# A change to a kernel

A Trainium2 kernel in raw Bass. Each change is traced through the code before it is run; then its result is given, and at the end why.

## The inputs

From the reference program:

~~~python
D_MODEL = 1024
BATCH = 1
SEQ = 512
DEPTH = 2
DEC_BATCH = 1
DEC_SEQ = 32
PAST_LEN = 1024
CHUNK = 64
HEAD_DIM = 64
A_HEADS = D_MODEL // 256
A_V_DIM = 2 * HEAD_DIM
A_WIDTH = A_HEADS * A_V_DIM
R_HEADS = D_MODEL // 256
R_KEY_DIM = HEAD_DIM
R_V_DIM = HEAD_DIM
R_WIDTH = R_HEADS * R_V_DIM
C_WIDTH = D_MODEL // 4
CONV_WIDTH = 31
MIX_WIDTH = A_WIDTH + R_WIDTH + C_WIDTH
_IN_COLS = [A_HEADS * 2 * HEAD_DIM, A_HEADS * 2 * HEAD_DIM, A_WIDTH,
            R_HEADS * R_KEY_DIM, R_HEADS * R_KEY_DIM, R_WIDTH, R_WIDTH, 2 * C_WIDTH]
IN_WIDTH = sum(_IN_COLS)
IN_SPLITS = [sum(_IN_COLS[:i + 1]) for i in range(len(_IN_COLS) - 1)]
N_BUCKETS = 32
MAX_DISTANCE = 128
Q_BLOCK = 128
ROPE_BASE = 10000.0
N_EXPERTS = 16
N_GROUPS = 4
EXPERTS_PER_GROUP = N_EXPERTS // N_GROUPS
TOP_K = 2
D_EXPERT = 512
PLE_DIM = 256
ALPHA = (2 * DEPTH) ** 0.25
BETA = (8 * DEPTH) ** -0.25
LN_EPS = 1e-5
NEG_INF = -1e30
kernel_name = "hybrid_streaming_encoder_step"
~~~

The reference program's inputs, by name, type and shape:

~~~text
x_prompt: float32 [1, 512, 1024]
x_sample: float32 [1, 32, 1024]
p_prompt: float32 [2, 1, 512, 256]
p_sample: float32 [2, 1, 32, 256]
cache_k: float32 [2, 1, 1024, 4, 128]
cache_v: float32 [2, 1, 1024, 4, 128]
state_ret: float32 [2, 1, 4, 64, 64]
state_conv: float32 [2, 1, 30, 256]
ln_emb_g: float32 [1024]
ln_emb_b: float32 [1024]
rel_bias: float32 [32, 4]
w_router: float32 [1024, 16]
b_router: float32 [16]
w_in: float32 [2, 1024, 3072]
lam_q1: float32 [2, 64]
lam_k1: float32 [2, 64]
lam_q2: float32 [2, 64]
lam_k2: float32 [2, 64]
subln_g: float32 [2, 128]
dw_w: float32 [2, 31, 256]
dw_b: float32 [2, 256]
conv_ln_g: float32 [2, 256]
conv_ln_b: float32 [2, 256]
w_out: float32 [2, 1024, 1024]
ln1_g: float32 [2, 1024]
ln1_b: float32 [2, 1024]
w_exp_gate: float32 [2, 16, 1024, 512]
w_exp_up: float32 [2, 16, 1024, 512]
w_exp_down: float32 [2, 16, 512, 1024]
ln2_g: float32 [2, 1024]
ln2_b: float32 [2, 1024]
w_ple_gate: float32 [2, 1024, 1024]
b_ple_gate: float32 [2, 1024]
w_ple_proj: float32 [2, 256, 1024]
~~~

## The kernel

This version passes the check below. Parts that the changes do not touch are left out, as marked.

~~~python
from contextlib import ExitStack
import numpy as np
import concourse.bass as bass
from concourse import mybir
F32 = mybir.dt.float32
I32 = mybir.dt.int32
ALU = mybir.AluOpType
ACT = mybir.ActivationFunctionType
X = mybir.AxisListType.X
P = 128
D = 1024
DEPTH = 2
SEQ, DEC = 512, 32
TOK = SEQ + DEC
TILES = 5
PAST = 1024
NKEY = PAST + DEC
H = 4
HD = 64
VD = 128
CW = 31
CH = 256
NE = 16
FF = 512
PLE = 256
KC = D // P
ALPHA = (2 * DEPTH) ** 0.25
EPS = 1e-5
NEG = -1e30
CHUNK = 64
MAXBLK = (2 * TOK - NE) // P + NE
MINBLK = -(-2 * TOK // P)
UPAD = (CW - 1) + SEQ + (CW - 1) + DEC
UOUT = UPAD - (CW - 1)
USAMP = SEQ + CW - 1
SLOTS = 6
REL0 = PAST + DEC - 1
NREL = 1184
GROUPS = (2, 5, 0, 1, 3, 4)
PIECES = [(g, t, half) for g in (3, 4) for t in range(TILES) for half in range(2)]
ATT_STEPS = 4 * 4 + 3
def pieces(u):
    return PIECES[u:] if u == ATT_STEPS - 1 else PIECES[u:u + 1]
ROWS = [P] * 4 + [DEC]
def span(t):
    return slice(t * P, t * P + ROWS[t])
FEATURE_BLOCKS = {5: (2, 0, 3, 1), 0: (0, 1, 2, 3), 1: (0, 1, 2, 3)}
HALF = TOK // 2
EARLY_PP = 2
def bank_plan():
    keys = []
    keys += [("x0", 0, 0), ("x0", 0, 1)]
    for t in range(TILES):
        keys += [("in", 2, t)] + [("x0", t + 1, a) for a in range(2) if t + 1 < TILES]
# ... lines 55 to 86 left out
WHERE, BANK_USES = bank_plan()
UNITS = [("in", g, k) for g in GROUPS for k in range(2)]
UNITS += [("ck", 0), ("ck", 1), ("cv", 0), ("cv", 1)]
UNITS += [("wo", n, k) for n in range(2) for k in range(2)]
BEFORE_BLOCKS = len(UNITS)
UNITS += [("pg", n, k) for n in range(2) for k in range(2)]
UNIT_AT = {u: (n % SLOTS, n // SLOTS) for n, u in enumerate(UNITS)}
SLOT_USES = len(UNITS) // SLOTS
assert len(UNITS) % SLOTS == 0
BLOCK_UNITS = [("gate", 0), ("gate", 1), ("up", 0), ("up", 1), ("down", 0), ("down", 1)]
BLOCK_SLOT = {u: (BEFORE_BLOCKS + n) % SLOTS for n, u in enumerate(BLOCK_UNITS)}
ROOTS = ["conv"] + [("att", i) for i in range(4)] + ["ret", "samp"]
ROOTS += [("ln1", t) for t in range(TILES)] + [("ln2", t) for t in range(TILES)]
ROOT_AT = {k: n for n, k in enumerate(ROOTS)}
TURNS = [(rows, t) for rows in ("conv", "ret") for t in range(TILES)]
UNITS_ATT = [(i, h) for i in range(4) for h in range(H)]
def constants():
    c = {}
    c["ident"] = np.eye(P, dtype=np.float32)
    c["flip"] = np.stack([np.eye(P)[::-1], np.kron(np.eye(4), np.eye(32)[::-1])], 1).astype(np.float32)
    c["before"] = np.triu(np.ones((P, P)), 1).astype(np.float32)
    rel = np.arange(NREL) - REL0
    n = np.abs(rel)
    nf = np.maximum(n, 1).astype(np.float32)
    large = 8 + (np.log(nf / np.float32(8)) / np.float32(np.log(16.0)) * np.float32(8)).astype(np.int32)
    bucket = np.where(rel > 0, 16, 0) + np.where(n < 8, n, np.minimum(large, 15))
    c["bucket"] = (bucket[None, :] == np.arange(32)[:, None]).astype(np.float32)
    pos = np.zeros((P, TILES))
    for t in range(TILES):
        pos[:, t] = np.arange(P) + (t * P if t < 4 else PAST)
    freq = 1.0 / (np.float32(10000.0) ** np.linspace(0.0, 1.0, 32, dtype=np.float32))
    ang = (pos.astype(np.float32)[:, :, None] * freq.astype(np.float32)).astype(np.float32)
    c["rot"] = np.stack([np.cos(ang.astype(np.float64)), np.sin(ang.astype(np.float64))], 1).astype(np.float32)
    lg = np.log1p(-np.exp2(-5.0 - np.arange(H)))
    i = np.arange(P)
    m = np.zeros((P, 2, 2, P))
    for h in range(H):
        d = i[None, :] - i[:, None]
        m[:, h % 2, h // 2, :] = np.where(d >= 0, np.exp(np.maximum(d, 0) * lg[h]), 0.0) * HD ** -0.5
    c["decay"] = m.astype(np.float32)
    r = np.zeros((P, 4, 4))
    for h in range(H):
        r[:, 0, (h % 2) * 2 + h // 2] = np.exp((i + 1) * lg[h])
        r[:, 1, h] = np.exp((P - 1 - i) * lg[h]) * HD ** -0.5
        r[:DEC, 2, h] = np.exp((DEC - 1 - i[:DEC]) * lg[h]) * HD ** -0.5
        r[HD * (h % 2):HD * (h % 2) + HD, 3, h // 2] = np.exp(P * lg[h])
        r[HD * (h % 2):HD * (h % 2) + HD, 3, 2 + h // 2] = np.exp(DEC * lg[h])
    c["rdec"] = r.astype(np.float32)
    c["lower"] = np.broadcast_to(np.tril(np.ones((NE, NE)), -1), (P, NE, NE)).astype(np.float32)
    c["blockno"] = np.broadcast_to(np.arange(MAXBLK)[:, None], (1, MAXBLK, NE)).astype(np.float32)
    c["first"] = np.broadcast_to(np.array([4, 3, 2, 1.0]), (P, 4)).astype(np.float32)
    v = np.ones((P, TILES))
    v[DEC:, 4] = 0
    c["valid"] = v.astype(np.float32)
    li = np.array([0.8 - 0.6 * np.exp(-0.3 * l) for l in range(DEPTH)])
    c["lam0"] = np.stack([li, 1.0 - li], 1).astype(np.float32)
    return c
def encoder_step(nc, a, o, c):
    ctx = ExitStack()
    with ctx:
        def sb(name, shape, dt=F32):
            return ctx.enter_context(nc.sbuf_tensor(name, list(shape), dt))
        def sem(name):
            return ctx.enter_context(nc.semaphore(name))
        psum = ctx.enter_context(nc.psum_tensor("psum", [P, 8, 512], F32))
        bank = [psum[:, i, :] for i in range(8)]
        ring = sb("ring", [P, SLOTS, 4, 512])
        x = sb("x", [P, TILES, D])
        xT = sb("xT", [P, KC, TOK])
        bias_p = sb("bias_p", [P, H, 512])
        bias_s = sb("bias_s", [P, NKEY])
        region = sb("region", [P, 23730])
        def part(at, *shape):
            n = int(np.prod(shape))
            ap = region[:, at:at + n]
            if len(shape) == 2:
                ap = ap.rearrange("p (a b) -> p a b", a=shape[0])
            elif len(shape) == 3:
                ap = ap.rearrange("p (a b c) -> p a b c", a=shape[0], b=shape[1])
            return ap, at + n
        at = 0
        qT, at = part(at, H, TOK)
        mixT = [qT[:, kc, :] for kc in range(4)] + [xT[:, kc, :] for kc in range(4, KC)]
        kT, at = part(at, H, TOK)
        v_tok, at = part(at, TILES, 512)
        samp0 = at
        rqk, at = part(at, TILES, 512)
        rvg, at = part(at, TILES, 512)
        rqkT, at = part(at, 4, TOK)
        samp1 = at
        conv_at = at
        uT, at = part(at, 2, UPAD)
        cT, at = part(at, 2, UOUT)
        zero_at = at
        pbuf, at = part(at, 3, 2, 512)
        inner = region[:, at - 3072:at - 3072 + 2560].rearrange("p (t h i) -> p t h i", t=TILES, h=4)
        soft0 = at
        pT, at = part(at, 2, 512)
        o_tok, at = part(at, 2, 512)
# ... lines 186 to 188 left out
        c_tok, at = part(at, TILES, CH)
        assert at <= 23730, at
        at = samp0 + TILES * 512
        sp, at = part(at, 2, NKEY)
        spT, at = part(at, 9, P)
        so, at = part(at, 2, P)
        assert at <= samp1
        at = 0
        yg, at = part(at, 2, 2, D)
# ... lines 198 to 200 left out
        lnp, at = part(at, 2, D)
        bple, at = part(at, D)
        wp, at = part(at, 2, D)
        prow, at = part(at, TILES, PLE)
        pleT, at = part(at, 2, TOK)
        plp, at = part(at, TILES, D)
        xe, at = part(at, D)
        xeT, at = part(at, KC, P)
        sg, at = part(at, 512)
        hb, at = part(at, 512)
        hT, at = part(at, 4, P)
        ye, at = part(at, D)
        lgT = region[0:NE, at + 16 * 80:at + 16 * 80 + TOK]
        rt, at = part(at, 24, 80)
        assert at <= 23730, at
        before_tile = rt[:, 19:21, :].rearrange("p a b -> p (a b)")[:, 0:NE * (TILES + 1)]
        at = 2 * D
        b_rows, at = part(at, 3, 512)
        b_rev, at = part(at, H, 512)
        bs_rev, at = part(at, NKEY)
        flip, at = part(at, 2, P)
        boh, at = part(at, NREL)
        relb, at = part(at, H)
        assert at <= zero_at
        zero, _ = part(zero_at, D)
        ident = sb("ident", [P, P])
        before = sb("before", [P, P])
        ones = sb("ones", [P, P])
        rot = sb("rot", [P, 2, TILES, 32])
        decay = sb("decay", [P, 2, 2, P])
        rdec = sb("rdec", [P, 4, 4])
        first = sb("first", [P, 4])
        valid = sb("valid", [P, TILES])
        w_rt = sb("w_rt", [P, KC, NE])
        b_rt = sb("b_rt", [P, NE])
        lamv = sb("lamv", [P, 4, HD])
# ... lines 237 to 247 left out
        crr = sb("conv_rr", [P, TILES])
        st = sb("st", [P, 2, 6])
        mv = sb("mv", [P, TILES, 2])
        ss = sb("ss", [P, TILES, 4])
        lam = sb("lam", [P, 4])
        sq4 = sb("sq4", [P, 4])
        nmax = sb("nmax", [P, 3, 2])
        psm = sb("psm", [P, 3, 2])
        pw = sb("pw", [P, 3, 2])
        idx = sb("idx", [P, 2, TILES], I32)
        gsel = sb("gsel", [P, 2, TILES])
        cumf = sb("cumf", [1, 2])
        ctl = sb("ctl", [1, 2 + MAXBLK], I32)
        XG = nc.dram_tensor("expert_rows", (MAXBLK * P, D), F32)
        BS = nc.dram_tensor("bias_rows", (H, NREL), F32)
        xg, bsd = XG.ap(), BS.ap()
        ygd = xg
        full = [sem(f"bank_full{i}") for i in range(8)]
        free = [sem(f"bank_free{i}") for i in range(8)]
        w_full = [sem(f"slot_full{i}") for i in range(SLOTS)]
        ring_free = sem("ring_free")
        b_full = [sem(f"block_slot_full{i}") for i in range(SLOTS)]
        consts_in = sem("consts_in")
        biasc_in = sem("bias_consts_in")
        emb_in = [sem(f"emb_in{t}") for t in range(TILES)]
        embp_in = sem("embp_in")
        small_in = sem("small_in")
        hw_in = sem("hw_in")
        hw_zero = sem("hw_zero")
        ln1p_in = sem("ln1p_in")
        ln2p_in = sem("ln2p_in")
        ple_in = sem("ple_in")
        ready0 = sem("setup_ready")
        zeroed = sem("zero_ready")
        xg_zeroed = sem("xg_zeroed")
        bias_ps = sem("bias_ps")
        bias_row = sem("bias_row")
        bias_out = sem("bias_out")
        bias_in = sem("bias_in")
        bias_done = sem("bias_done")
        x_ready = sem("x_ready")
        x1_ready = sem("x1_ready")
        x2_ready = sem("x2_ready")
        root_ask = sem("root_ask")
        root_got = sem("root_got")
        sig_done = sem("sig_done")
        u_done = sem("u_done")
        conv_done = sem("conv_done")
        rot_done = sem("rot_done")
        rkd_done = sem("rkd_done")
        r_done = sem("ret_state_done")
        rg_done = sem("ret_gate_done")
        inner_done = sem("inner_done")
        ret_done = sem("ret_done")
        c_copied = sem("conv_copied")
# ... lines 303 to 368 left out
        def use(key):
            return WHERE[key][0]
        def B(key):
            return bank[WHERE[key][0]]
        def taken(l, key):
            b, n = WHERE[key]
            return l * BANK_USES[b] + n
        def slot(u):
            s = UNIT_AT[u][0] if u in UNIT_AT else BLOCK_SLOT[u]
            return ring[:, s, :, :]
        def loads(l, u):
            return l * SLOT_USES + UNIT_AT[u][1]
        def root_no(l, key):
            return TILES + l * len(ROOTS) + ROOT_AT[key]
        block = ctx.enter_context(nc.Block())
        @block.sync
        def _(sp_):
            e = sp_
            def hold(signal, count):
                e.wait_ge(signal, count)
                e.sem_inc(sp_pass, 1)
            xp = a["x_prompt"][0].rearrange("(t p) d -> p t d", p=P)
            for t in range(4):
                e.dma_start(x[:, t, :], xp[:, t, :]).then_inc(emb_in[t], 16)
                if t == 0:
                    e.dma_start(emb_lnp[:, 0, :], a["ln_emb_g"].partition_broadcast(P)).then_inc(embp_in, 16)
                    e.dma_start(emb_lnp[:, 1, :], a["ln_emb_b"].partition_broadcast(P)).then_inc(embp_in, 16)
            e.dma_start(x[0:DEC, 4, :], a["x_sample"][0]).then_inc(emb_in[4], 16)
            e.wait_ge(bias_row, 3)
            for n in range(3):
                w = min(512, NREL - 512 * n)
                e.dma_start(bsd[:, 512 * n:512 * n + w], b_rows[0:H, n, 0:w]).then_inc(bias_out, 16)
            e.wait_ge(bias_out, 48)
            for h in range(H):
                off = h * NREL + REL0 - (SEQ - 1)
                e.dma_start(b_rev[:, h, :], bass.AP(BS, off, [[1, P], [1, 512]])).then_inc(bias_in, 16)
                e.dma_start(bs_rev[32 * h:32 * h + 32, :], bass.AP(BS, h * NREL, [[1, DEC], [1, NKEY]])).then_inc(bias_in, 16)
            w_in = a["w_in"].rearrange("l (k c p) (g n) -> p l k c g n", p=P, c=4, n=512)
            w_out = a["w_out"].rearrange("l (k c p) (h n) -> p l k c h n", p=P, c=4, n=512)
            w_pg = a["w_ple_gate"].rearrange("l (k c p) (h n) -> p l k c h n", p=P, c=4, n=512)
            ck = a["cache_k"].rearrange("l b (k c p) h d -> p (l b) k c (h d)", p=P, c=4)
            cv = a["cache_v"].rearrange("l b (k c p) h d -> p (l b) k c (h d)", p=P, c=4)
            wg = a["w_exp_gate"].rearrange("l e (k c p) f -> p (l e) k c f", p=P, c=4)
            wu = a["w_exp_up"].rearrange("l e (k c p) f -> p (l e) k c f", p=P, c=4)
            wd = a["w_exp_down"].rearrange("l e (c p) (k n) -> p (l e) k c n", p=P, n=512)
            def one(ap):
                return ap.rearrange("p l c n -> p (l c) n")
            def released(l, u):
                if u[0] == "ck":
                    return ck_full[1], H * (l + 1)
                if u[0] == "cv":
                    return so_full, l + 1
# ... lines 421 to 429 left out
            with e.Fori(0, DEPTH) as l:
                L = bass.ds(l, 1)
                def unit(u):
# ... lines 433 to 439 left out
                    if u[0] == "in":
                        src = one(w_in[:, L, u[2], :, u[1], :])
                    elif u[0] == "wo":
                        src = one(w_out[:, L, u[2], :, u[1], :])
                    elif u[0] == "pg":
                        src = one(w_pg[:, L, u[2], :, u[1], :])
                    else:
                        src = one((ck if u[0] == "ck" else cv)[:, L, u[1], :, :])
                    e.dma_start(slot(u), src).then_inc(w_full[UNIT_AT[u][0]], 16)
                for u in UNITS[:2]:
                    unit(u)
# ... lines 451 to 472 left out
                for t in range(TILES):
                    key = ("in", 2, t)
                    hold(free[use(key)], taken(l, key) + 1 + 1)
                    dst = ovp[:, L, t, :] if t < 4 else ovs[:, L, :]
                    e.dma_start(dst.rearrange("p l n -> p (l n)"), v_tok[0:ROWS[t], t, :]).then_inc(out_v, 16)
                for u in UNITS[12:14]:
                    unit(u)
                for t in range(TILES):
                    key = ("ktok", t)
                    hold(free[use(key)], taken(l, key) + 1 + 1)
                    dst = okp[:, L, t, :] if t < 4 else oks[:, L, :]
                    e.dma_start(dst.rearrange("p l n -> p (l n)"), k_tok[0:ROWS[t], t, :]).then_inc(out_k, 16)
                hold(tail_done, l + 1)
                for n, name in ((0, "new_conv_prompt"), (1, "new_conv_sample")):
# ... lines 487 to 516 left out
                def part_of(name, k, le):
                    for n in range(2):
                        u = (name, n)
                        s = BLOCK_SLOT[u]
                        src = {"gate": wg, "up": wu, "down": wd}[name]
                        done = {"gate": gate_full, "up": up_full, "down": dn_full[n]}[name]
                        hold(done, base + k + 1)
                        e.dma_start(ring[:, s, :, :], one(src[:, le, n, :, :])).then_inc(b_full[s], 16)
                def rows_of(k, src):
                    hold(xe_turned, base + k + 1)
                    e.dma_start(xe, src).then_inc(xe_full, 16)
                def expert(k):
                    return bass.ds(l * NE + e.value_load(ctl[0:1, bass.ds(k + 2, 1)], min_val=0, max_val=NE - 1), 1)
                hold(scattered, 16 * 2 * TILES * (l + 1))
                rows_of(0, xg[0:P, :])
# ... lines 532 to 534 left out
                with e.Fori(0, mid) as k:
                    part_of("gate", k + 1, expert(k + 1))
                    part_of("up", k + 1, expert(k + 1))
                    rows_of(k + 2, xg[bass.ds((k + 2) * P, P), :])
                    part_of("down", k, expert(k))
                part_of("gate", mid + 1, expert(mid + 1))
# ... lines 541 to 559 left out
            e.wait_ge(out_k, 16 * TILES * DEPTH + 1)
            e.wait_ge(out_c, 32 * DEPTH + 1)
            e.wait_ge(out_r, 16 * 2 * H * DEPTH)
        @block.gpsimd
        def _(pl):
            def root(number, cols):
                pl.wait_ge(root_ask, number + 1)
                pl.tensor_tensor(rr[:, 0:cols], rq[:, 0:cols], half[:, 0:cols], ALU.pow).then_inc(root_got, 1)
            pl.memset(half[:], -0.5)
            pl.memset(rq[:], 1.0)
            pl.memset(ones[:], 1.0)
            pl.memset(hw[:], 0.0).then_inc(hw_zero, 1)
            pl.memset(zero, 0.0).then_inc(zeroed, 1)
            for t in range(TILES):
                root(t, 1)
            pl.wait_ge(zeroed, 1)
            for n in range(MAXBLK):
                pl.dma_start(xg[n * P:(n + 1) * P, :], zero).then_inc(xg_zeroed, 16)
            with pl.Fori(0, DEPTH) as l:
                for key in ROOTS[:7]:
                    root(root_no(l, key), 20 if key == "ret" else 5 if key == "conv" else 1 if key == "samp" else 4)
                for t in range(TILES):
                    root(root_no(l, ("ln1", t)), 1)
                pl.wait_ge(picked, l + 1)
                pl.sem_inc(pool_pass, 1)
                pl.wait_ge(xg_zeroed, 16 * MAXBLK)
                for t in range(TILES):
                    for n in range(2):
                        pl.indirect_dma_start(out=xg, out_offset=bass.IndirectOffsetOnAxis(ap=idx[0:ROWS[t], n, t:t + 1], axis=0),
                                              in_=x[0:ROWS[t], t, :], in_offset=None).then_inc(scattered, 16)
                pl.wait_ge(routed, l + 1)
                pl.sem_inc(pool_pass, 1)
                base = pl.value_load(ctl[0:1, 0:1], min_val=0, max_val=MAXBLK * (DEPTH - 1))
                mid = pl.value_load(ctl[0:1, 1:2], min_val=MINBLK - 2, max_val=MAXBLK - 2)
                pl.wait_ge(y_out, 16 * (base + mid + 2) + 1)
                pl.sem_inc(pool_pass, 1)
                for t in range(TILES):
                    if t >= 2:
                        pl.wait_ge(yg_used, TILES * l + t - 1)
                        pl.sem_inc(pool_pass, 1)
                    for n in range(2):
                        pl.indirect_dma_start(out=yg[0:ROWS[t], t % 2, n, :], out_offset=None, in_=ygd,
                                              in_offset=bass.IndirectOffsetOnAxis(ap=idx[0:ROWS[t], n, t:t + 1], axis=0)).then_inc(yg_full[t % 2][n], 16)
                    if t >= 1:
                        root(root_no(l, ("ln2", t - 1)), 1)
                root(root_no(l, ("ln2", TILES - 1)), 1)
        def rows_out(pe, l, i):
            pe.wait_ge(o_done, 4 * l + i + 1 + 1)
            for h in range(H):
                m = pe.transpose(bank[6 + i % 2][:, h * P:(h + 1) * P], o_tok[:, i % 2, h * P:(h + 1) * P], ident[:])
            m.then_inc(oT_full, 1)
        def sample_sum(pe, out, chunks, rows, weights):
            pe.sem_inc(pe_pass, 1)
            for kc in chunks:
                for c in range(4):
                    m = pe.matmul(out[DEC * c:DEC * c + DEC, 0:P], rows(kc), weights(kc)[:, c * P:(c + 1) * P], start=kc == 0, stop=kc == KC - 1)
            return m
        @block.tensor
        def _(pe):
            def room(l, key):
                b = use(key)
                pe.wait_ge(free[b], taken(l, key) + 1)
            def turned(l, key):
                pe.wait_ge(free[use(key)], taken(l, key) + 1 + 1)
            def turn_tile(l, name, ready, t):
                pe.wait_ge(ready, TILES * l + t + 1)
                for s in range(2):
                    key = (name, t, s)
                    room(l, key)
                    if t == 4:
                        pe.sem_inc(pe_pass, 1)
                    for q in range(4):
                        m = pe.transpose(B(key)[:, q * ROWS[t]:(q + 1) * ROWS[t]],
                                         x[0:ROWS[t], t, (4 * s + q) * P:(4 * s + q + 1) * P],
                                         ident[0:ROWS[t], 0:ROWS[t]])
                    m.then_inc(full[use(key)], 1)
            pe.wait_ge(biasc_in, 16 * 3)
            for n in range(3):
                w = min(512, NREL - 512 * n)
                pe.matmul(bank[n][0:H, 0:w], relb[0:32, :], boh[0:32, 512 * n:512 * n + w], start=True, stop=True).then_inc(bias_ps, 1)
            pe.wait_ge(bias_in, 16 * 2 * H)
            pe.wait_ge(bias_row, 3)
            for h in range(H):
                pe.matmul(bank[h][:, :], flip[:, 0, :], b_rev[:, h, :], start=True, stop=True).then_inc(bias_ps, 1)
            for n in range(3):
                w = min(512, NKEY - 512 * n)
                pe.matmul(bank[4 + n][:, 0:w], flip[:, 1, :], bs_rev[:, 512 * n:512 * n + w], start=True, stop=True).then_inc(bias_ps, 1)
            pe.wait_ge(bias_done, 7)
            pe.wait_ge(consts_in, 16 * 9)
            with pe.Fori(0, DEPTH) as l:
                turn_tile(l, "x0", x_ready, 0)
                for t in range(TILES):
                    key = ("in", 2, t)
                    turned(l, ("x0", t, 0))
                    turned(l, ("x0", t, 1))
                    room(l, key)
                    if t == 4:
                        m = sample_sum(pe, B(key), range(KC), lambda kc: xT[:, kc, SEQ:TOK], lambda kc: slot(("in", 2, kc // 4))[:, kc % 4, :])
                        m.then_inc(full[use(key)], 1)
                        break
                    for kc in range(KC):
                        u = ("in", 2, kc // 4)
                        if t == 0 and kc % 4 == 0:
# ... lines 663 to 704 left out
                room(l, ("tail",))
                for n, end in enumerate((CW - 1 + SEQ, UPAD)):
                    for s in range(2):
                        m = pe.transpose(B(("tail",))[0:CW - 1, (2 * n + s) * P:(2 * n + s + 1) * P], uT[:, s, end - (CW - 1):end], ident[:])
# ... lines 709 to 712 left out
                for u in range(ATT_STEPS):
                    if u < n_att:
# ... lines 715 to 718 left out
                        for m2 in range(2):
                            r = slice(HD * m2, HD * m2 + HD)
                            m = pe.matmul(bank[m2][:, 0:nk], qT[r, h, span(i)], kT[r, h, 0:nk], start=True, stop=True)
                        m.then_inc(s_full, 1)
                    for g, t, half in pieces(u):
# ... lines 724 to 728 left out
                        if (g, t) == (4, 4):
                            m = sample_sum(pe, bank[3], range(4 * half, 4 * half + 4), lambda kc: xT[:, kc, SEQ:TOK], lambda kc: slot(("in", 4, kc // 4))[:, kc % 4, :])
                            if half == 1:
                                m.then_inc(g_full[g], 1)
# ... lines 733 to 857 left out
                def logits(t):
                    for s in range(2):
                        turned(l, ("x1", t, s))
                    key = ("logT", t)
                    room(l, key)
                    pe.sem_inc(pe_pass, 1)
                    for kc in range(KC):
                        m = pe.matmul(B(key)[0:NE, 0:ROWS[t]], w_rt[:, kc, :], xT[:, kc, span(t)], start=kc == 0, stop=kc == KC - 1)
                    m.then_inc(full[use(key)], 1)
# ... lines 867 to 933 left out
                def project(t):
                    turned(l, ("pT", t))
                    for n in range(2):
                        key = ("pp", t, n)
                        room(l, key)
                        for s in range(2):
                            m = pe.matmul(B(key)[0:ROWS[t], :], pleT[:, s, span(t)], wp[:, s, n * 512:(n + 1) * 512], start=s == 0, stop=s == 1)
                        m.then_inc(full[use(key)], 1)
# ... lines 942 to 959 left out
                def turn_rows(k):
                    pe.wait_ge(xe_full, 16 * (base + k + 1))
                    for q in range(KC):
                        m = pe.transpose(bank[q // 4][:, (q % 4) * P:(q % 4 + 1) * P], xe[:, q * P:(q + 1) * P], ident[:])
                    m.then_inc(xe_turned, 1)
                def into_expert(k, name, b, used, done):
                    pe.wait_ge(used, base + k + 1)
                    for kc in range(KC):
                        s = BLOCK_SLOT[(name, kc // 4)]
                        if kc % 4 == 0:
                            pe.wait_ge(b_full[s], 16 * (base + k + 1))
                        m = pe.matmul(bank[b][:, :], xeT[:, kc, :], ring[:, s, kc % 4, :], start=kc == 0, stop=kc == KC - 1)
                    m.then_inc(done, 1)
                def gate(k):
                    pe.wait_ge(xeT_done, 2 * (base + k + 1))
                    into_expert(k, "gate", 2, silu_done, gate_full)
                def up(k):
                    into_expert(k, "up", 3, h_done, up_full)
                def turn_hidden(k):
                    pe.wait_ge(h_done, base + k + 1 + 1)
                    for q in range(4):
                        m = pe.transpose(bank[4 + 3 * (q // 2)][:, (q % 2) * P:(q % 2 + 1) * P], hb[:, q * P:(q + 1) * P], ident[:])
                    m.then_inc(hT_full, 1)
                def down(k):
                    pe.wait_ge(hT_done, 2 * (base + k + 1))
                    pe.wait_ge(ye_done, 2 * (base + k) + 1)
                    for n in range(2):
                        s = BLOCK_SLOT[("down", n)]
                        pe.wait_ge(b_full[s], 16 * (base + k + 1))
                        for q in range(4):
                            m = pe.matmul(bank[5 + n][:, :], hT[:, q, :], ring[:, s, q, :], start=q == 0, stop=q == 3)
                        m.then_inc(dn_full[n], 1)
# ... lines 992 to 1009 left out
                for t in range(TILES):
                    turned(l, ("x2", t, 0))
                    turned(l, ("x2", t, 1))
                    for n in range(2):
                        key = ("pg", t, n)
                        room(l, key)
                        if t == 4:
                            m = sample_sum(pe, B(key), range(KC), lambda kc: xT[:, kc, SEQ:TOK], lambda kc: slot(("pg", n, kc // 4))[:, kc % 4, :])
                            m.then_inc(full[use(key)], 1)
                            continue
# ... lines 1020 to 1030 left out
        def values(sc, l, i):
            sc.wait_ge(pv_full, len(UNITS_ATT) * l + 4 * i + 4)
            if i >= 2:
                sc.wait_ge(oT_full, 4 * l + i - 1)
            sc.wait_ge(o_done, 4 * l + i + 1)
            for h in range(H):
                c = slice(h * VD, (h + 1) * VD)
                sc.activation(o_tok[:, i % 2, c], bank[6 + i % 2][:, c], ACT.Square, accum_out=sq4[:, h:h + 1])
            sc.drain()
            sc.activation(o_tok[:, i % 2, :], bank[6 + i % 2][:, :], ACT.Copy).then_inc(sq_done, 1)
        def quarters(sc, dst, src):
            for c in range(4):
                m = sc.activation(dst[:, c * P:(c + 1) * P], src[DEC * c:DEC * c + DEC, 0:P], ACT.Copy)
            return m
        def gates(sc, l, t):
            for n in range(2):
                sc.wait_ge(pg_sum, 2 * (TILES * l + t) + n + 1)
                sc.activation(xe[0:ROWS[t], n * 512:(n + 1) * 512], xe[0:ROWS[t], n * 512:(n + 1) * 512], ACT.Sigmoid).then_inc(pg_sig, 1)
        @block.scalar
        def _(sc):
            def filled(l, key):
                sc.wait_ge(full[use(key)], taken(l, key) + 1)
            def take(l, key, dst, src, func=ACT.Copy):
                filled(l, key)
                sc.activation(dst, src, func).then_inc(free[use(key)], 1)
            def quad(ap, r):
                return ap[:, 0:4 * r].rearrange("p (q r) -> p q r", q=4)
            for dst, src in ((boh[0:32], c["bucket"]), (relb[0:32], a["rel_bias"]), (flip, c["flip"])):
                sc.dma_start(dst, src).then_inc(biasc_in, 16)
            for signal in (*free, ring_free, out_k, out_c, o_done, silu_done, h_done, ye_done, y_out, gate_full, up_full, *dn_full, xe_turned):
                sc.sem_inc(signal, 1)
            consts = [(ident[:], c["ident"]), (rot[:], c["rot"]), (before[:], c["before"]),
                      (decay[:], c["decay"]), (rdec[:], c["rdec"]), (first[:], c["first"]), (valid[:], c["valid"]),
                      (w_rt[:], a["w_router"].rearrange("(c p) e -> p c e", p=P)),
                      (b_rt[:], a["b_router"].partition_broadcast(P))]
            for dst, src in consts:
                sc.dma_start(dst, src).then_inc(consts_in, 16)
            for n in range(3):
                w = min(512, NREL - 512 * n)
                sc.wait_ge(bias_ps, n + 1)
                sc.activation(b_rows[0:H, n, 0:w], bank[n][0:H, 0:w], ACT.Copy).then_inc(bias_row, 1)
            for h in range(H):
                sc.wait_ge(bias_ps, 4 + h)
                sc.activation(bias_p[:, h, :], bank[h][:, :], ACT.Copy).then_inc(bias_done, 1)
            for n in range(3):
                w = min(512, NKEY - 512 * n)
                sc.wait_ge(bias_ps, 8 + n)
                sc.activation(bias_s[:, 512 * n:512 * n + w], bank[4 + n][:, 0:w], ACT.Copy).then_inc(bias_done, 1)
            with sc.Fori(0, DEPTH) as l:
                def values_out(t):
                    key = ("in", 2, t)
                    if t == 4:
                        filled(l, key)
                        quarters(sc, v_tok[0:DEC, 4, :], B(key)).then_inc(free[use(key)], 1)
                        return
                    take(l, key, v_tok[0:ROWS[t], t, :], B(key)[0:ROWS[t], :])
                for t in range(TILES):
                    for s in range(2):
                        key = ("x0", t, s)
                        take(l, key, xT[:, 4 * s:4 * s + 4, span(t)], quad(B(key), ROWS[t]))
                    if t > 0:
                        values_out(t - 1)
                values_out(TILES - 1)
# ... lines 1094 to 1107 left out
                for t in range(TILES):
                    key = ("convT", t)
                    filled(l, key)
                    sc.activation(c_tok[0:ROWS[t], t, :], B(key)[0:ROWS[t], 0:CH], ACT.Copy).then_inc(free[use(key)], 1)
                    sc.drain()
                    sc.sem_inc(c_copied, 1)
                n_att = len(UNITS_ATT)
                def rows_in(i):
                    sc.wait_ge(oT_full, 4 * l + i + 1)
                    sc.activation(qT[:, :, span(i)], quad(bank[6 + i % 2], P), ACT.Copy).then_inc(oT_done, 1)
                for u in range(ATT_STEPS):
                    if u < n_att:
# ... lines 1120 to 1125 left out
                    for g, t, half in pieces(u):
# ... lines 1127 to 1133 left out
                        else:
                            sc.activation(rvg[:, t, :], bank[3][:, :], ACT.Copy).then_inc(g_used[4], 1)
                    if 2 <= u < n_att + 2:
                        w = u - 2
                        nk = (UNITS_ATT[w][0] + 1) * P
                        sc.wait_ge(pT_full, n_att * l + w + 1)
                        sc.activation(pT[:, w % 2, 0:nk], bank[4 + w % 2][:, 0:nk], ACT.Copy).then_inc(pT_done, 1)
                    if u >= 7 and (u - 7) % 4 == 0:
                        values(sc, l, (u - 7) // 4)
# ... lines 1143 to 1155 left out
                for h in range(H):
                    for n in range(2):
                        sc.wait_ge(ck_full[n], H * l + h + 1)
                        sc.activation(kcT[:, h % 2, n * 512:(n + 1) * 512], bank[5 + n][:, :], ACT.Copy).then_inc(ck_done[n], 1)
                for n, (rows, t) in enumerate(TURNS):
                    r, f = ROWS[t], 4 if rows == "ret" else 6
                    sc.wait_ge(mt_full, len(TURNS) * l + n + 1)
                    sc.activation(xT[:, f:f + 2, span(t)], bank[5 + n % 2][:, 0:2 * r].rearrange("p (s r) -> p s r", s=2), ACT.Copy).then_inc(mt_done, 1)
                sc.wait_ge(ss_max, l + 1)
                for m2 in range(2):
                    m = sc.activation(sp[:, m2, :], sp[:, m2, :], ACT.Exp, bias=nmax[:, 0, m2:m2 + 1], accum_out=psm[:, 0, m2:m2 + 1])
                m.then_inc(ss_exp, 1)
                sc.wait_ge(sT_full, 3 * l + 1)
                sc.activation(spT[:, 0:4, :], quad(bank[0], P), ACT.Copy).then_inc(sT_done, 1)
                sc.wait_ge(sT_full, 3 * l + 3)
                sc.activation(spT[0:DEC, 8, :], bank[2][0:DEC, 0:P], ACT.Copy).then_inc(sT_done, 1)
                sc.wait_ge(soT_full, l + 1)
                sc.activation(qT[:, :, SEQ:TOK], quad(bank[4], DEC), ACT.Copy).then_inc(soT_done, 1)
                def sample_out(name, n):
                    key = (name, 4, n)
                    filled(l, key)
                    quarters(sc, ye[0:DEC, n * 512:(n + 1) * 512], B(key)).then_inc(free[use(key)], 1)
                    sc.drain()
                    sc.sem_inc(sample_ready, 1)
# ... lines 1180 to 1203 left out
                def rows_half(k, first=False):
                    sc.wait_ge(xe_turned, base + k + 1 + 1)
                    if not first:
                        sc.wait_ge(up_full, base + k + 1)
                    sc.activation(xeT[:, 0:4, :], quad(bank[0], P), ACT.Copy).then_inc(xeT_done, 1)
                def silu(k):
                    sc.wait_ge(gate_full, base + k + 1 + 1)
                    sc.wait_ge(h_done, base + k + 1)
                    sc.activation(sg, bank[2][:, :], ACT.Silu).then_inc(silu_done, 1)
                def hidden_half(k):
                    sc.wait_ge(hT_full, base + k + 1)
                    sc.activation(hT[:, 0:2, :], bank[4][:, 0:2 * P].rearrange("p (q r) -> p q r", q=2), ACT.Copy).then_inc(hT_done, 1)
                def result(k, dst):
                    sc.wait_ge(dn_full[0], base + k + 1 + 1)
                    sc.wait_ge(y_out, 16 * (base + k) + 1)
                    sc.activation(ye[:, 0:512], bank[5][:, :], ACT.Copy).then_inc(ye_done, 1)
                    sc.wait_ge(ye_done, 2 * (base + k + 1) + 1)
                    sc.dma_start(dst, ye).then_inc(y_out, 16)
                rows_half(0, first=True)
                silu(0)
                rows_half(1)
                hidden_half(0)
                silu(1)
                with sc.Fori(0, mid) as k:
                    rows_half(k + 2)
                    result(k, ygd[bass.ds(k * P, P), :])
                    hidden_half(k + 1)
                    silu(k + 2)
                result(mid, ygd[bass.ds((mid) * P, P), :])
                hidden_half(mid + 1)
                result(mid + 1, ygd[bass.ds((mid + 1) * P, P), :])
                for t in range(TILES):
                    for s in range(2):
# ... lines 1237 to 1245 left out
        def _(ve):
            asked = []
            def filled(l, key):
                ve.wait_ge(full[use(key)], taken(l, key) + 1)
            def quad(ap, r):
                return ap[:, 0:4 * r].rearrange("p (q r) -> p q r", q=4)
            def root_of(number, src, cols, scale=None, after=None):
                ve.drain()
                if after is not None:
                    ve.wait_ge(*after)
                if scale is None:
                    ve.tensor_scalar(rq[:, 0:cols], src, EPS, None, ALU.add).then_inc(root_ask, 1)
                else:
                    ve.tensor_scalar(rq[:, 0:cols], src, scale, EPS, ALU.mult, ALU.add).then_inc(root_ask, 1)
                ve.wait_ge(root_got, number + 1)
            def norm(number, t, ready, lnp=lnp):
                r = ROWS[t]
                ve.drain()
                for n in range(2):
                    ve.bn_stats(st[0:r, n, :], x[0:r, t, n * 512:(n + 1) * 512])
                ve.drain()
                ve.bn_aggr(mv[0:r, t, :], st[0:r, :, :].rearrange("p a b -> p (a b)"))
                ve.drain()
                ve.tensor_scalar(rq[0:r, 0:1], mv[0:r, t, 1:2], EPS, None, ALU.add).then_inc(root_ask, 1)
                ve.wait_ge(root_got, number + 1)
                ve.scalar_tensor_tensor(x[0:r, t, :], x[0:r, t, :], mv[0:r, t, 0:1], lnp[0:r, 0, :], ALU.subtract, ALU.mult)
                ve.drain()
                ve.scalar_tensor_tensor(x[0:r, t, :], x[0:r, t, :], rr[0:r, 0:1], lnp[0:r, 1, :], ALU.mult, ALU.add).then_inc(ready, 1)
            ve.memset(ss[:], 1.0)
            ve.memset(mv[:], 1.0)
            ve.memset(cumf[:], 0.0)
            ve.memset(rst[:, 0, :, :], 0.0)
            ve.wait_ge(hw_zero, 1)
            ve.wait_ge(embp_in, 32)
            for t in range(TILES):
                ve.wait_ge(emb_in[t], 16)
                norm(t, t, x_ready, emb_lnp)
            ve.wait_ge(bias_done, 7)
            ve.memset(bias_p[0:CHUNK, :, 512 - CHUNK:512], NEG)
            with ve.Fori(0, DEPTH) as l:
                n_att = len(UNITS_ATT)
                def free_after(m, key):
                    m.then_inc(free[use(key)], 1)
                key = ("hw",)
                filled(l, key)
                ve.tensor_copy(hwT[:], B(key)[:, 0:2 * HD].rearrange("p (s r) -> p s r", s=2)).then_inc(free[use(key)], 1)
                ve.drain()
                ve.memset(uT[:, :, 0:CW - 1], 0.0)
                ve.tensor_copy(uT[:, :, USAMP:USAMP + CW - 1], hwT[:, :, 0:CW - 1])
                for s in range(2):
                    for half in range(2):
                        key = ("in", 5, s, half)
                        ve.wait_ge(sig_done, 4 * l + 2 * s + half + 1)
                        filled(l, key)
                        prompt = min(SEQ - half * HALF, HALF)
                        u0, c0 = CW - 1 + half * HALF, half * HALF
                        m = ve.tensor_tensor(uT[:, s, u0:u0 + prompt], B(key)[:, 0:prompt], cT[:, s, c0:c0 + prompt], ALU.mult)
                        if prompt < HALF:
                            m = ve.tensor_tensor(uT[:, s, UPAD - DEC:UPAD], B(key)[:, prompt:HALF], cT[:, s, SEQ:TOK], ALU.mult)
                        m.then_inc(free[use(key)], 1)
                        ve.sem_inc(free[use(("in", 5, 2 + s, half))], 1)
                taps = [(j, s) for j in range(CW) for s in range(2)]
                def convolve(n):
                    for _ in range(min(n, len(taps))):
                        j, s = taps.pop(0)
                        if s == 0:
                            ve.drain()
                        src = uT[:, s, j:j + UOUT]
                        if j == 0:
                            m = ve.tensor_scalar(cT[:, s, :], src, hwT[:, s, 32:33], hwT[:, s, HD - 1:HD], ALU.mult, ALU.add)
                        else:
                            m = ve.scalar_tensor_tensor(cT[:, s, :], src, hwT[:, s, 32 + j:33 + j], cT[:, s, :], ALU.mult, ALU.add)
                        if not taps:
                            m.then_inc(conv_done, 1)
# ... lines 1320 to 1383 left out
                def combine(w):
                    nk = (UNITS_ATT[w][0] + 1) * P
                    ve.wait_ge(p_exp, n_att * l + w + 1)
                    ve.reciprocal(pw[:, w % 3, :], psm[:, w % 3, :])
                    ve.drain()
                    ve.tensor_tensor(pw[:, w % 3, 1:2], pw[:, w % 3, 1:2], lam[:, 0:1], ALU.mult)
                    ve.tensor_scalar(pbuf[:, w % 3, 0, 0:nk], pbuf[:, w % 3, 0, 0:nk], pw[:, w % 3, 0:1], None, ALU.mult)
                    ve.drain()
                    ve.scalar_tensor_tensor(pbuf[:, w % 3, 0, 0:nk], pbuf[:, w % 3, 1, 0:nk], pw[:, w % 3, 1:2], pbuf[:, w % 3, 0, 0:nk], ALU.mult, ALU.add).then_inc(p_done, 1)
                def norm_rows(i):
                    root_of(root_no(l, ("att", i)), sq4[:], 4, 1.0 / VD, (sq_done, 4 * l + i + 1))
                    ov = o_tok[:, i % 2, :].rearrange("p (h d) -> p h d", h=H)
                    ve.tensor_tensor(ov, ov, rr[:, 0:4].unsqueeze(2).to_broadcast([P, H, VD]), ALU.mult)
                    ve.drain()
                    ve.tensor_tensor(ov, ov, subg[:].unsqueeze(1).to_broadcast([P, H, VD]), ALU.mult).then_inc(o_done, 1)
                ve.wait_ge(xg_zeroed, 16 * MAXBLK)
                for u in range(n_att + 1):
                    if u < n_att:
# ... lines 1402 to 1404 left out
                        ve.scalar_tensor_tensor(pbuf[:, u % 3, :, 0:nk], psum[:, 0:2, 0:nk], HD ** -0.5,
                                                bias_p[:, h, 512 - nk:512].unsqueeze(1).to_broadcast([P, 2, nk]), ALU.mult, ALU.add).then_inc(s_used, 1)
                        ve.drain()
                        ve.tensor_reduce(nmax[:, u % 3, :], pbuf[:, u % 3, :, 0:nk], X, ALU.max, negate=True).then_inc(s_max, 1)
                    if u >= 1:
                        combine(u - 1)
# ... lines 1411 to 1470 left out
                ve.drain()
                ve.tensor_reduce(nmax[:, 0, :], sp, X, ALU.max, negate=True).then_inc(ss_max, 1)
                ve.wait_ge(ss_exp, l + 1)
                ve.reciprocal(pw[:, 0, :], psm[:, 0, :])
# ... lines 1475 to 1503 left out
                def R(i, a=0, b=80):
                    return rt[:, i, a:b]
                def by(ap, n):
                    return ap.rearrange("p (g e) -> p g e", e=n)
                def over(ap, n):
                    return ap.unsqueeze(2).to_broadcast([ap.shape[0], ap.shape[1], n])
                def tt(out, p, q, op):
                    m = ve.tensor_tensor(out, p, q, op)
                    ve.drain()
                    return m
                def red(out, p, op):
                    ve.tensor_reduce(out, p, X, op)
                    ve.drain()
                def one_hot(values, best, cand, top, out, n):
                    tt(by(cand, 4), by(values, 4), over(best, 4), ALU.is_equal)
                    tt(by(cand, 4), by(cand, 4), first[:].unsqueeze(1).to_broadcast([P, n, 4]), ALU.mult)
                    red(top, by(cand, 4), ALU.max)
                    tt(by(out, 4), by(cand, 4), over(top, 4), ALU.is_equal)
# ... lines 1522 to 1594 left out
                def rows_half(k, first=False):
                    ve.wait_ge(xe_turned, base + k + 1 + 1)
                    if not first:
                        ve.wait_ge(up_full, base + k + 1)
                    ve.tensor_copy(xeT[:, 4:8, :], quad(bank[1], P)).then_inc(xeT_done, 1)
                def hidden(k):
                    ve.wait_ge(silu_done, base + k + 1 + 1)
                    ve.wait_ge(up_full, base + k + 1 + 1)
                    ve.tensor_tensor(hb, sg, bank[3][:, :], ALU.mult).then_inc(h_done, 1)
                def hidden_half(k):
                    ve.wait_ge(hT_full, base + k + 1)
                    ve.tensor_copy(hT[:, 2:4, :], bank[7][:, 0:2 * P].rearrange("p (q r) -> p q r", q=2)).then_inc(hT_done, 1)
                def result(k):
                    ve.wait_ge(dn_full[1], base + k + 1 + 1)
                    ve.wait_ge(y_out, 16 * (base + k) + 1)
                    ve.tensor_copy(ye[:, 512:1024], bank[6][:, :]).then_inc(ye_done, 1)
# ... lines 1611 to 1663 left out
_INS = ["x_prompt", "x_sample", "p_prompt", "p_sample", "cache_k", "cache_v", "state_ret", "state_conv",
# ... lines 1665 to 1667 left out
_OUTS = [("y_prompt", (1, SEQ, D)), ("y_sample", (1, DEC, D)),
# ... lines 1669 to 1672 left out
def kernel(**inputs):
# ... lines 1674 to 1679 left out
    for name in _INS:
        v = _np.ascontiguousarray(inputs[name])
        arrays[f"in_{name}_dram"] = v
        ins[name] = nc.dram_tensor(f"in_{name}_dram", v.shape, _mybir.dt.from_np(v.dtype), kind="ExternalInput").ap()
    for name, v in constants().items():
        v = _np.ascontiguousarray(v)
        arrays[f"const_{name}_dram"] = v
        consts[name] = nc.dram_tensor(f"const_{name}_dram", v.shape, _mybir.dt.from_np(v.dtype), kind="ExternalInput").ap()
    for name, shape in _OUTS:
        outs[name] = nc.dram_tensor(f"out_{name}_dram", shape, _mybir.dt.float32, kind="ExternalOutput").ap()
# ... lines 1690 to 1693 left out
~~~

## The check

Each version is built for the chip and then run in the instruction-level simulator with its race detector on. The run must end, and the outputs must be finite and agree with the reference within bounds. A version can fail by a data race, a semaphore race, a deadlock, NaN or inf, wrong values, a read of memory that it has not written, or a refusal by the build. The simulator fills memory that was never written with NaN and refuses most reads of bytes that still belong to an earlier tile.

## Change 1, to the kernel above

~~~diff
--- before.py
+++ after.py
@@ -103,7 +103,6 @@
 def constants():
     c = {}
     c["ident"] = np.eye(P, dtype=np.float32)
-    c["flip"] = np.stack([np.eye(P)[::-1], np.kron(np.eye(4), np.eye(32)[::-1])], 1).astype(np.float32)
     c["before"] = np.triu(np.ones((P, P)), 1).astype(np.float32)
     rel = np.arange(NREL) - REL0
     n = np.abs(rel)
@@ -216,9 +215,6 @@
         before_tile = rt[:, 19:21, :].rearrange("p a b -> p (a b)")[:, 0:NE * (TILES + 1)]
         at = 2 * D
         b_rows, at = part(at, 3, 512)
-        b_rev, at = part(at, H, 512)
-        bs_rev, at = part(at, NKEY)
-        flip, at = part(at, 2, P)
         boh, at = part(at, NREL)
         relb, at = part(at, H)
         assert at <= zero_at
@@ -284,7 +280,6 @@
         bias_row = sem("bias_row")
         bias_out = sem("bias_out")
         bias_in = sem("bias_in")
-        bias_done = sem("bias_done")
         x_ready = sem("x_ready")
         x1_ready = sem("x1_ready")
         x2_ready = sem("x2_ready")
@@ -394,15 +389,6 @@
                     e.dma_start(emb_lnp[:, 0, :], a["ln_emb_g"].partition_broadcast(P)).then_inc(embp_in, 16)
                     e.dma_start(emb_lnp[:, 1, :], a["ln_emb_b"].partition_broadcast(P)).then_inc(embp_in, 16)
             e.dma_start(x[0:DEC, 4, :], a["x_sample"][0]).then_inc(emb_in[4], 16)
-            e.wait_ge(bias_row, 3)
-            for n in range(3):
-                w = min(512, NREL - 512 * n)
-                e.dma_start(bsd[:, 512 * n:512 * n + w], b_rows[0:H, n, 0:w]).then_inc(bias_out, 16)
-            e.wait_ge(bias_out, 48)
-            for h in range(H):
-                off = h * NREL + REL0 - (SEQ - 1)
-                e.dma_start(b_rev[:, h, :], bass.AP(BS, off, [[1, P], [1, 512]])).then_inc(bias_in, 16)
-                e.dma_start(bs_rev[32 * h:32 * h + 32, :], bass.AP(BS, h * NREL, [[1, DEC], [1, NKEY]])).then_inc(bias_in, 16)
             w_in = a["w_in"].rearrange("l (k c p) (g n) -> p l k c g n", p=P, c=4, n=512)
             w_out = a["w_out"].rearrange("l (k c p) (h n) -> p l k c h n", p=P, c=4, n=512)
             w_pg = a["w_ple_gate"].rearrange("l (k c p) (h n) -> p l k c h n", p=P, c=4, n=512)
@@ -572,6 +558,10 @@
             pl.memset(zero, 0.0).then_inc(zeroed, 1)
             for t in range(TILES):
                 root(t, 1)
+            pl.wait_ge(bias_out, 48)
+            for h in range(H):
+                pl.dma_start(bias_p[:, h, :], bass.AP(BS, h * NREL + REL0 - (SEQ - P), [[-1, P], [1, 512]])).then_inc(bias_in, 16)
+                pl.dma_start(bias_s[32 * h:32 * h + 32, :], bass.AP(BS, h * NREL + DEC - 1, [[-1, DEC], [1, NKEY]])).then_inc(bias_in, 16)
             pl.wait_ge(zeroed, 1)
             for n in range(MAXBLK):
                 pl.dma_start(xg[n * P:(n + 1) * P, :], zero).then_inc(xg_zeroed, 16)
@@ -633,18 +623,10 @@
                                          x[0:ROWS[t], t, (4 * s + q) * P:(4 * s + q + 1) * P],
                                          ident[0:ROWS[t], 0:ROWS[t]])
                     m.then_inc(full[use(key)], 1)
-            pe.wait_ge(biasc_in, 16 * 3)
+            pe.wait_ge(biasc_in, 16 * 2)
             for n in range(3):
                 w = min(512, NREL - 512 * n)
                 pe.matmul(bank[n][0:H, 0:w], relb[0:32, :], boh[0:32, 512 * n:512 * n + w], start=True, stop=True).then_inc(bias_ps, 1)
-            pe.wait_ge(bias_in, 16 * 2 * H)
-            pe.wait_ge(bias_row, 3)
-            for h in range(H):
-                pe.matmul(bank[h][:, :], flip[:, 0, :], b_rev[:, h, :], start=True, stop=True).then_inc(bias_ps, 1)
-            for n in range(3):
-                w = min(512, NKEY - 512 * n)
-                pe.matmul(bank[4 + n][:, 0:w], flip[:, 1, :], bs_rev[:, 512 * n:512 * n + w], start=True, stop=True).then_inc(bias_ps, 1)
-            pe.wait_ge(bias_done, 7)
             pe.wait_ge(consts_in, 16 * 9)
             with pe.Fori(0, DEPTH) as l:
                 turn_tile(l, "x0", x_ready, 0)
@@ -1055,7 +1037,7 @@
                 sc.activation(dst, src, func).then_inc(free[use(key)], 1)
             def quad(ap, r):
                 return ap[:, 0:4 * r].rearrange("p (q r) -> p q r", q=4)
-            for dst, src in ((boh[0:32], c["bucket"]), (relb[0:32], a["rel_bias"]), (flip, c["flip"])):
+            for dst, src in ((boh[0:32], c["bucket"]), (relb[0:32], a["rel_bias"])):
                 sc.dma_start(dst, src).then_inc(biasc_in, 16)
             for signal in (*free, ring_free, out_k, out_c, o_done, silu_done, h_done, ye_done, y_out, gate_full, up_full, *dn_full, xe_turned):
                 sc.sem_inc(signal, 1)
@@ -1069,13 +1051,8 @@
                 w = min(512, NREL - 512 * n)
                 sc.wait_ge(bias_ps, n + 1)
                 sc.activation(b_rows[0:H, n, 0:w], bank[n][0:H, 0:w], ACT.Copy).then_inc(bias_row, 1)
-            for h in range(H):
-                sc.wait_ge(bias_ps, 4 + h)
-                sc.activation(bias_p[:, h, :], bank[h][:, :], ACT.Copy).then_inc(bias_done, 1)
-            for n in range(3):
-                w = min(512, NKEY - 512 * n)
-                sc.wait_ge(bias_ps, 8 + n)
-                sc.activation(bias_s[:, 512 * n:512 * n + w], bank[4 + n][:, 0:w], ACT.Copy).then_inc(bias_done, 1)
+                sc.wait_ge(bias_row, n + 1)
+                sc.dma_start(bsd[:, 512 * n:512 * n + w], b_rows[0:H, n, 0:w]).then_inc(bias_out, 16)
             with sc.Fori(0, DEPTH) as l:
                 def values_out(t):
                     key = ("in", 2, t)
@@ -1280,7 +1257,7 @@
             for t in range(TILES):
                 ve.wait_ge(emb_in[t], 16)
                 norm(t, t, x_ready, emb_lnp)
-            ve.wait_ge(bias_done, 7)
+            ve.wait_ge(bias_in, 16 * 2 * H)
             ve.memset(bias_p[0:CHUNK, :, 512 - CHUNK:512], NEG)
             with ve.Fori(0, DEPTH) as l:
                 n_att = len(UNITS_ATT)
~~~

### Trace

1. The diff, in order.
- `constants`: drops `c["flip"]`.
- Region parts: `b_rev`, `bs_rev` and `flip` go, so `boh` and `relb` move down.
- Semaphores: `bias_done` goes.
- Sync: loses the three `bsd` stores and eight reversed loads.
- Pool: gains `wait_ge(bias_out, 48)` and eight loads into `bias_p` and `bias_s`, with partition step -1 on the DRAM side, each adding 16 to `bias_in`.
- PE: `biasc_in` target 48 becomes 32; the flip matmuls go, with the waits on `bias_in`, `bias_row` and `bias_done`.
- Scalar: two setup loads instead of three; the seven PSUM copies to `bias_p`/`bias_s` go; `wait_ge(bias_row, n + 1)` and the `bsd` store come in.
- Vector: waits `bias_in` 128 instead of `bias_done` 7.

2. Are the new addresses the same values? Before, `b_rev[p]` started at REL0-511+p, and flip row p took row 127-p: REL0-384-p+j. After: REL0-(512-128)-p+j, the same. REL0 is 1055. At p=0 the row is 671..1182, at p=64 it is 607..1118, at p=127 it is 544..1055, all within 0..1183. For samples, the old value is (31-r)+j inside each block of 32; the new one is `DEC - 1` = 31, minus r, plus j. At r=0 it is 31..1086, at r=31 it is 0..1055. Values and bounds agree for each h, with offset h*1184.

3. Is the new DMA operand legal? The negative step is on DRAM, in dim 0; the SBUF side takes its partitions from its own dim 0, and the last dim is contiguous. A source may overlap itself. No cast occurs. Whether the builder takes a step of -1 in DRAM is something the Trainium skill does not say; no printed line refuses it. This remains an uncertainty, not a fault.

4. Is the DRAM round trip ordered? Scalar copies into `b_rows` for n=0, 1, 2, each adding 1 to `bias_row`; `wait_ge(bias_row, n + 1)` meets 1, 2, 3, then issues the store. These waits are exact, as one in-order engine raises the count. Widths are 512, 512, 160, total 1184, all of `BS`. Pool waits for 48 = 3*16, which needs all three stores complete. The DMA page of the Trainium skill says a full increment means landed data. The loads then raise `bias_in` to 2*4*16 = 128, and Vector waits for exactly 128 before its `memset` of `bias_p`. The chain closes.

5. Can the Pool wait deadlock? Pool executes `root(t, 1)` for all five tiles first, so Vector's setup norms can finish. Scalar's copies need only `bias_ps` 1..3, which need `biasc_in` 32 from two loads. Neither needs Pool. `bias_out` reaches 48, so there is no cycle.

6. Does moving `boh` and `relb` overlap something live? `b_rows` is 2048..3583, `boh` 3584..4767, `relb` 4768..4771. `qT` is 0..2175, `kT` 2176..4351, `v_tok` 4352..6911. The first `v_tok` tile, 4352..4863, covers the end of `boh` and `relb`. Scalar writes it after waiting `bias_ps` 3, when PE has read both. `qT` and `kT` overlap `b_rows`, whose store must end first. Their first writers are in left-out lines; work downstream of Vector's `bias_in` wait is covered because `bias_in` 128 implies `bias_out` 48. The rest is not printed, so no fault is claimed.

7. Which waits went with the removed PE block, and what did they guard? Setup matmuls write banks 0, 1, 2; Scalar reads them into `b_rows`. Before, `pe.wait_ge(bias_row, 3)` and `pe.wait_ge(bias_done, 7)` stood between those reads and PE's writes in the loop. After the change, PE waits only `consts_in` 144 and enters the loop.

8. Does `room` replace that guard? At l=0 `turn_tile(l, "x0", x_ready, 0)` waits `x_ready` 1, then `free[use(key)]` at `taken + 1`. For a bank's first use this is 1. That 1 is supplied by Scalar's `sc.sem_inc(signal, 1)` over `*free`, placed before the three `b_rows` copies. It therefore says nothing about them. The `consts_in` DMAs are also issued before the copies.

9. Does `x_ready` order the copies? Vector's `norm(0, ...)` needs `hw_zero` (Pool), `embp_in` 32 and `emb_in[0]` 16 (sync DMAs), and `root_got` (Pool). None follows from a Scalar copy; sync no longer waits on `bias_row` at all. So PE's transposes for ("x0",0,0) and ("x0",0,1) have no path from Scalar's reads of banks 0..2.

10. How far does the hole reach? Next, PE runs `turned(l, ("x0", 0, 0))`, which needs Scalar's loop copy. Scalar is strict FIFO, and this copy follows the setup copies, so from there on all banks are safe. Only the banks of the first two keys matter. `bank_plan` is partly left out; the printed part lists ("x0",0,0) and ("x0",0,1) first but not their banks. If either is 0, 1 or 2, PE writes a bank that Scalar may still read, the collision the PSUM page of the Trainium skill warns of. The assignment cannot be settled here.

11. Do the other removed names linger? Among printed lines no `flip`, `b_rev`, `bs_rev` or `bias_done` remains; `kernel` iterates over `constants()`, and dropping one entry is harmless there.

12. Weighing. Values, counts and the round trip hold. What is exposed is the PSUM hand-over at loop entry: the initial `free` credit predates Scalar's reads of banks 0..2, and both guarding waits were removed. The first two keys in the plan plausibly take low banks, giving an unordered PE write against a Scalar read. Second, far behind, is a refusal of the negative step. The forecast is a data race, tempered by the unseen bank assignment.

Verdict before the run: it fails with a data race (chance of passing: 36 in 100).

### Result

The version was refused by the build.

~~~text
ValueError: I-764: neuron-cc cannot compile the DMA traced at kernel.py:563. Its source access pattern on bias_rows is [[-1, 128], [1, 512]] ([step, count] in elements, after Bass reshaped it to match the other side), starting at element 671. Dim 0 has a step of -1, and only a later dim may step backwards through DRAM. Issue one DMA for each step of dim 0, or copy in forward order and reorder afterwards (a matmul with a flipped identity reverses the partitions of finite values).
  line 1668, in kernel: r = _run(nc, [arrays], core_ids=[0])
~~~

## Trying a fix

The message refuses Pool's first `bias_p` load: h = 0 starts at 1055 - 384 = 671, and `[[-1, P], [1, 512]]`, added by the change, steps dim 0 back through DRAM. The `bias_s` load has the same slip. The destination keeps its partitions in dim 0, so the source needs a forward step there. With each table stored 128 times at pitch 1184, a step of 1183 moves one row on and one element back: the same values, last dim contiguous. The stores can repeat their source; one DMA per row would need hundreds. Steps 7 to 10 also show a hole at PE's loop entry, a fault if, as is likely, the first keys use banks 0 to 2; `bias_row` 3 closes it without the flip matmuls.

~~~diff
--- before.py
+++ after.py
@@ -256,5 +256,5 @@
         ctl = sb("ctl", [1, 2 + MAXBLK], I32)
         XG = nc.dram_tensor("expert_rows", (MAXBLK * P, D), F32)
-        BS = nc.dram_tensor("bias_rows", (H, NREL), F32)
+        BS = nc.dram_tensor("bias_rows", (H, P, NREL), F32)
         xg, bsd = XG.ap(), BS.ap()
         ygd = xg
@@ -561,6 +561,6 @@
             pl.wait_ge(bias_out, 48)
             for h in range(H):
-                pl.dma_start(bias_p[:, h, :], bass.AP(BS, h * NREL + REL0 - (SEQ - P), [[-1, P], [1, 512]])).then_inc(bias_in, 16)
-                pl.dma_start(bias_s[32 * h:32 * h + 32, :], bass.AP(BS, h * NREL + DEC - 1, [[-1, DEC], [1, NKEY]])).then_inc(bias_in, 16)
+                pl.dma_start(bias_p[:, h, :], bass.AP(BS, h * P * NREL + REL0 - (SEQ - P), [[NREL - 1, P], [1, 512]])).then_inc(bias_in, 16)
+                pl.dma_start(bias_s[32 * h:32 * h + 32, :], bass.AP(BS, h * P * NREL + DEC - 1, [[NREL - 1, DEC], [1, NKEY]])).then_inc(bias_in, 16)
             pl.wait_ge(zeroed, 1)
             for n in range(MAXBLK):
@@ -628,4 +628,5 @@
                 w = min(512, NREL - 512 * n)
                 pe.matmul(bank[n][0:H, 0:w], relb[0:32, :], boh[0:32, 512 * n:512 * n + w], start=True, stop=True).then_inc(bias_ps, 1)
+            pe.wait_ge(bias_row, 3)
             pe.wait_ge(consts_in, 16 * 9)
             with pe.Fori(0, DEPTH) as l:
@@ -1053,5 +1054,5 @@
                 sc.activation(b_rows[0:H, n, 0:w], bank[n][0:H, 0:w], ACT.Copy).then_inc(bias_row, 1)
                 sc.wait_ge(bias_row, n + 1)
-                sc.dma_start(bsd[:, 512 * n:512 * n + w], b_rows[0:H, n, 0:w]).then_inc(bias_out, 16)
+                sc.dma_start(bsd[:, :, 512 * n:512 * n + w], b_rows[0:H, n, 0:w].unsqueeze(1).to_broadcast([H, P, w])).then_inc(bias_out, 16)
             with sc.Fori(0, DEPTH) as l:
                 def values_out(t):
~~~

Every DRAM step is now forward and every element read is written: at p = 127 the columns are 544 to 1055, at r = 31 they are 0 to 1055. The counts 48 and 128 stand. PE's wait on `bias_row` 3 needs nothing from PE's loop, so it adds no cycle. The risks are a broadcast SBUF source that the build may refuse, and a left-out write of `qT` or `kT` that may overtake the stores from `b_rows`. Passing is more likely than not. Chance of passing: 73 in 100.

The patched version passed the check.

The run confirms that the build takes the forward pattern and the repeated source, and that the check then passes; the patched version was not run on a chip. The patch cures the fault for the check. It gives up a compact `BS`, now `(H, P, NREL)`, and any overlap of PE's loop entry with Scalar's `b_rows` copies. PE's `bias_row` wait rests on a guess at `bank_plan` and was not tested alone.

## Why change 1 failed

The deciding rule comes from the build's message alone: a DMA's DRAM source may not step backwards in dim 0, though a later dim may. The original kernel loaded `b_rev` and `bs_rev` forwards, with a step of 1, and left the reversal of the partitions to the `flip` matmuls, so it never met the rule.

On a chip. The build refuses this version, so no program exists and nothing reaches a chip.

The trace in hindsight. Step 3 went wrong. It saw the partition step of -1 and wrote "no printed line refuses it", so it took the absence of a printed rule for weak evidence of a fault. Step 12 then ranked a refusal "far behind" a race that depended on unprinted bank assignments. The printed code held a hint: the passing version loaded forwards and spent seven `flip` matmuls on reversing, and the change moved that reversal into dim 0 of the DMA source. The address sums of step 2 are right, but they show only which values are meant, not that the pattern can be built. Step 1 calls the eight old loads reversed; their source steps were all 1, and only the row order that they produced was reversed, so its wording hides this hint.

Steps 7 to 10 name a possible second fault at PE's loop entry. The build stopped before it could show, and the patched version restores `pe.wait_ge(bias_row, 3)` before the loop. No run had the forward loads without that wait, so whether the race was real stays unsettled.

To carry over. When a DMA is to read DRAM in reverse, check the sign of the step in dim 0 of its source pattern: a step of -1 there was refused by the build, while by the message a later dim may step backwards. A forward diagonal read of row copies whose row is one element longer than the step gives the same order with positive steps.
